# A change to a kernel

A Trainium2 kernel in Tile for eight cores. Each change is traced through the code before it is run; then its result is given, and at the end why.

## The inputs

From the reference program:

~~~python
D_MODEL = 1024
BATCH = 1
SEQ = 1024
DEPTH = 1
CHUNK = 64
Q_BLOCK = 128
HEAD_DIM = 64
MIX_WIDTH = D_MODEL
A_WIDTH = MIX_WIDTH // 2
B_WIDTH = MIX_WIDTH - A_WIDTH
A_HEADS = A_WIDTH // HEAD_DIM
B_HEADS = B_WIDTH // HEAD_DIM
KV_LATENT = 128
IDX_HEADS = 4
IDX_DIM = 32
TOPK_MAX = 256
NUM_BUCKETS = 32
MAX_DISTANCE = 128
ROPE_BASE = 10000.0
RMS_EPS = 1e-6
GN_EPS = 1e-5
FFN_HIDDEN = ((-(-(8 * D_MODEL) // 3) + 255) // 256) * 256
IN_SIZES = [A_WIDTH, KV_LATENT, IDX_HEADS * IDX_DIM, IDX_DIM, IDX_HEADS,
            B_WIDTH, B_WIDTH, B_WIDTH, B_WIDTH]
IN_WIDTH = sum(IN_SIZES)
IN_OFFSETS = [int(o) for o in np.cumsum(IN_SIZES)[:-1]]
kernel_name = "hybrid_dsa_retention_chunk_causal"
_drawn_inputs = setup_float32
def setup_float32(seed: int = 0) -> dict:
    key = jax.random.key(0)
    ks = jax.random.split(key, 20)
    f32 = jnp.float32
    def nrm(k, shape, fan_in):
        return jax.random.normal(k, shape, f32) * fan_in ** -0.5
    def gain(k, shape):
        return 1.0 + 0.02 * jax.random.normal(k, shape, f32)
    return {
        "x": jax.random.normal(ks[0], (BATCH, SEQ, D_MODEL), f32),
        "norm1_w": gain(ks[1], (DEPTH, D_MODEL)),
        "w_in": nrm(ks[2], (DEPTH, D_MODEL, IN_WIDTH), D_MODEL),
        "q_norm_w": gain(ks[3], (DEPTH, HEAD_DIM)),
        "k_norm_w": gain(ks[4], (DEPTH, HEAD_DIM)),
        "kv_norm_w": gain(ks[5], (DEPTH, KV_LATENT)),
        "w_uk": nrm(ks[6], (DEPTH, KV_LATENT, HEAD_DIM), KV_LATENT),
        "w_uv": nrm(ks[7], (DEPTH, KV_LATENT, HEAD_DIM), KV_LATENT),
        "rel_bias": 0.1 * jax.random.normal(ks[8], (NUM_BUCKETS, A_HEADS), f32),
        "ret_gn_w": gain(ks[9], (DEPTH, B_WIDTH)),
        "ret_gn_b": 0.02 * jax.random.normal(ks[10], (DEPTH, B_WIDTH), f32),
        "w_out": nrm(ks[11], (DEPTH, MIX_WIDTH, D_MODEL), MIX_WIDTH),
        "norm2_w": gain(ks[12], (DEPTH, D_MODEL)),
        "w_gate": nrm(ks[13], (DEPTH, D_MODEL, FFN_HIDDEN), D_MODEL),
        "w_up": nrm(ks[14], (DEPTH, D_MODEL, FFN_HIDDEN), D_MODEL),
        "w_down": nrm(ks[15], (DEPTH, FFN_HIDDEN, D_MODEL), FFN_HIDDEN),
    }
def setup_float32(seed=0):
    import zlib
    import numpy as np
    out = dict(_drawn_inputs(seed))
    spreads = {}
    factors = {'q_norm_w': 8.0,
     'k_norm_w': 8.0,
     'kv_norm_w': 8.0,
     'rel_bias': 8.0,
     'ret_gn_w': 31.586,
     'ret_gn_b': 29.857,
     'norm2_w': 13.065}
    for name, (base, spread) in spreads.items():
        noise = np.random.default_rng([zlib.crc32(name.encode()), seed]).standard_normal(out[name].shape)
        drawn = base * np.exp(spread * noise) if base else spread * noise
        out[name] = __import__('jax').numpy.asarray(drawn.astype(out[name].dtype))
    for name, factor in factors.items():
        out[name] = (out[name] * factor).astype(out[name].dtype)
    return out
def setup_inputs():
    return {k: jnp.asarray(v).astype(jnp.bfloat16) for k, v in setup_float32(0).items()}
~~~

## The kernel

This version passes the check below.

~~~python
import numpy as np
import ml_dtypes
import concourse.bass as bass
import concourse.tile as tile
from concourse import mybir
A = mybir.AluOpType
F = mybir.ActivationFunctionType
AX = mybir.AxisListType
f32 = mybir.dt.float32
bf16 = mybir.dt.bfloat16
RG = [list(range(8))]
EPS = 1e-6
GN_EPS = 1e-5
NEG = -1.0e30
BAD = -1.0e9
RAMP = 0.9e-24
NPASS = 9
NF = 2816
def input_shard_spec():
    return {"x": (None, ("core_a", "core_b", "hbm"), None)}
def _tables():
    p = np.arange(128)
    lg = np.log1p(-(2.0 ** (-5.0 - np.arange(8))))
    t = np.arange(1024)
    inv = 10000.0 ** (-np.arange(32) / 32.0)
    ang = (t[:, None].astype(np.float32) * inv[None].astype(np.float32)).astype(np.float64)
    per = np.zeros((1024, 144), np.float32)
    per[:, 0:32] = np.cos(ang)
    per[:, 32:64] = np.sin(ang)
    n = (t // 64 + 1) * 64
    p64 = np.where(n > 256, 1.0 / np.maximum(n - 256, 1), 1.0)
    g = 0.25 / n
    z = np.zeros(1024)
    per[:, 132:136] = np.stack([-g, g * 1e21, 1.01 / 256 + 2.02 * g, 0.505 / 256 - 0.01 * g], 1)
    per[:, 136:140] = np.stack([g, -g * 1e21, -1.01 * p64 - 2.02 * g, 0.505 * p64 + 0.01 * g], 1)
    per[:, 140:144] = np.stack([z - 1e-10, z + 1e11, z + 2.02e-10, z - 1e-12], 1)
    for r in range(8):
        for r2 in range(r):
            for pr in range(4):
                h = 2 * pr + p // 64
                per[r * 128:(r + 1) * 128, 68 + r2 * 4 + pr] = np.exp(128.0 * (r - 1 - r2) * lg[h])
    per[:, 100:108] = np.exp((127 - (t % 128))[:, None] * lg[None]) / 8.0
    per[:, 124:132] = np.where(n > 256, 0.5, 99.0)[:, None] - np.arange(8)[None]
    base = np.zeros((8, 128, 1024), np.float32)
    c = np.arange(1024)
    for r in range(8):
        base[r] = -c[None] * RAMP
        base[r][:, c < (7 - r) * 128] = BAD
        base[r][:64, 960:] = BAD
    ident = np.eye(128)
    i = np.arange(128)
    D = np.zeros((128, 8, 128))
    for h in range(8):
        D[:, h] = np.where(i[None] >= p[:, None], np.exp((i[None] - p[:, None]).clip(0) * lg[h]), 0) / 8.0
    QD = np.zeros((128, 4, 128))
    for pr in range(4):
        QD[:, pr] = np.exp((i[None] + 1) * lg[2 * pr + p // 64][:, None])
    cb = np.concatenate([ident, ident[::-1], D.reshape(128, -1), QD.reshape(128, -1), np.kron(np.eye(2), np.eye(64) - 1 / 64)], 1).astype(ml_dtypes.bfloat16)
    rel = np.arange(383) - 255
    nn = np.abs(rel)
    nf = np.maximum(nn, 1).astype(np.float32)
    large = 8 + (np.log(nf / np.float32(8)) / np.float32(np.log(16.0)) * np.float32(8)).astype(np.int32)
    large = np.minimum(large, 15)
    bkt = np.where(rel > 0, 16, 0) + np.where(nn < 8, nn, large)
    oh = np.zeros((32, 768), np.float32)
    oh[bkt, np.arange(383)] += 1
    oh[15, :383] -= 1
    oh[:, 384:384 + 383] = oh[:, 382::-1]
    return per, base.reshape(1024, 1024), cb, oh.astype(ml_dtypes.bfloat16)
def kernel(tc, ins, outs):
    nc = tc.nc
    V, S, G, T, SP = nc.vector, nc.scalar, nc.gpsimd, nc.tensor, nc.sync
    per_np, base_np, cb_np, oh_np = _tables()
    per_d = nc.inline_tensor(per_np, name="t_per")
    base_d = nc.inline_tensor(base_np, name="t_base")
    cb_d = nc.inline_tensor(cb_np, name="t_cb")
    oh_d = nc.inline_tensor(oh_np, name="t_oh")
    tb_d = nc.dram_tensor("t_bias", [8, 768], bf16, kind="Internal")
    w_in = ins["w_in"][0].rearrange("(k p) n -> p k n", p=128)
    w_out = ins["w_out"][0].rearrange("(k p) n -> p k n", p=128)
    w_g = ins["w_gate"][0].rearrange("(k p) n -> p k n", p=128)
    w_u = ins["w_up"][0].rearrange("(k p) n -> p k n", p=128)
    w_d = ins["w_down"][0].rearrange("(k p) n -> p k n", p=128)
    def bvec(name, n):
        ap = ins[name]
        return bass.AP(ap.tensor if hasattr(ap, "tensor") else ap, 0, [[0, 128], [1, n]])
    def dep(a, b, sync=True):
        tc.add_manual_dep(
            a.ins, b.ins.name,
            mybir.DependencyInfo(
                mybir.DependencyClass.Sync if sync else mybir.DependencyClass.NoSync,
                mybir.DependencyReason.DATA), reason="order")
    with tc.sbuf_pool(name="wbig", bufs=1) as WP, tc.sbuf_pool(name="per", bufs=1) as P, \
            tc.sbuf_pool(name="wk", bufs=2) as K, tc.psum_pool(name="ps", bufs=1) as PS:
        def pa(name):
            return PS.tile([128, 1024], f32, name=name, tag="A", bufs=2)
        def pb(name, shape, dt=f32):
            return PS.tile(shape, dt, name=name, tag="B", bufs=2)
        def pr_(name, shape, dt=f32):
            return PS.tile(shape, dt, name=name, tag="R", bufs=2)
        NT = [(0, 512), (512, 1024), (1024, 1536), (1536, 2048), (2048, 2560), (2560, 2816)]
        U0 = 45632
        O0 = U0 + 45056
        WIN = WP.tile([128, 8, 2852], bf16, name="WIN", offset=0)
        WOUT = WP.tile([128, 8, 1024], bf16, name="WOUT", offset=O0)
        WU = [WP.tile([128, 8, b - a], bf16, name="WU%d" % i, offset=U0 + i * 8192) for i, (a, b) in enumerate(NT)]
        WG = [WP.tile([128, 8, b - a], bf16, name="WG%d" % i, offset=i * 8192) for i, (a, b) in enumerate(NT)]
        WDA = [WP.tile([128, 16, 256], bf16, name="WDA%d" % c, offset=(c // 2) * 8192 + (U0 if c % 2 else 0)) for c in range(4)]
        WDB = [WP.tile([128, 6, 256], bf16, name="WDB%d" % c, offset=16384 + (c % 2) * 3072 + (U0 if c // 2 else 0)) for c in range(4)]
        LB = WP.tile([128, 8, 1024], bf16, name="LB", offset=U0 + 24576)
        PC = [(0, 256), (256, 512), (512, 768), (768, 1024)]
        EVO = [WP.tile([128, 8, b - a], bf16, name="EVO%d" % i, offset=O0 + a * 16) for i, (a, b) in enumerate(PC)]
        with tc.manual_schedule(engines={mybir.EngineType.PE, mybir.EngineType.Activation, mybir.EngineType.DVE, mybir.EngineType.Pool}):
            def rsq(out, in0, add, tmp, n=1):
                V.tensor_scalar(out=tmp, in0=in0, scalar1=add, scalar2=None, op0=A.add)
                G.tensor_tensor(out=out, in0=tmp, in1=mh[:, 0:n], op=A.pow)
            last = [None]
            def ld(out, in_, gate=None):
                d = SP.dma_start(out=out, in_=in_)
                if last[0] is not None:
                    dep(d, last[0], False)
                if gate is not None:
                    dep(d, gate)
                last[0] = d
                return d
            def ldw(src, a, b, gate=None):
                return ld(WIN[:, :, a:b], src[:, :, a:b], gate)
            x = P.tile([128, 1024], bf16, name="x")
            ld(x[:], ins["x"][0])
            cb = P.tile([128, 1920], bf16, name="cb")
            cbi = P.tile([128, 128], bf16, name="cbi")
            S.dma_start(out=cbi[:], in_=cb_d[:, 0:128])
            vec = P.tile([8, 128], bf16, name="vec")
            vec2 = P.tile([9, 128], bf16, name="vec2")
            ld(vec[0:8, :], ins["norm1_w"][0].rearrange("(k p) -> k p", p=128))
            S.dma_start(out=vec2[0:8, :], in_=ins["norm2_w"][0].rearrange("(k p) -> k p", p=128))
            S.dma_start(out=vec2[8:9, :], in_=ins["kv_norm_w"][0:1, :])
            wz = K.tile([128, 512], bf16, name="wz", tag="pe")
            V.memset(wz[:], 0.0)
            mh = P.tile([128, 8], f32, name="mh")
            V.memset(mh[:], -0.5)
            act0 = P.tile([128, 1], f32, name="act0")
            S.activation(out=act0[:], in_=mh[:, 0:1], func=F.Exp)
            ldw(w_in, 512, 804)
            wkv = P.tile([128, 128], bf16, name="wkv")
            ld(wkv[:, 0:64], ins["w_uk"][0])
            ld(wkv[:, 64:128], ins["w_uv"][0])
            pid_sp = SP.partition_id()
            per = P.tile([128, 144], f32, name="per")
            ld(per[:], per_d[bass.ds(pid_sp * 128, 128), :])
            base = K.tile([128, 1024], f32, name="base", tag="sc")
            ld(base[:], base_d[bass.ds(pid_sp * 128, 128), :])
            ldw(w_in, 0, 512)
            knw = P.tile([128, 64], bf16, name="knw")
            ld(knw[:], bvec("k_norm_w", 64))
            rb = P.tile([32, 8], bf16, name="rb")
            ld(rb[:], ins["rel_bias"][:, :])
            oh = K.tile([32, 768], bf16, name="oh", tag="zf2")
            ld(oh[:], oh_d[:, :])
            qnw = P.tile([128, 64], bf16, name="qnw")
            ld(qnw[:], bvec("q_norm_w", 64))
            ld(WIN[:, 0:2, 1316:1828], w_in[:, 0:2, 1316:1828])
            ident = cbi[:]
            flip = cb[:, 128:256]
            Dt = cb[:, 256:1280]
            QDt = cb[:, 1280:1792]
            Ct = cb[:, 1792:1920]
            EVIK = P.tile([96, 15, 128], bf16, name="EVIK", tag="evik")
            EVK = P.tile([128, 15, 194], bf16, name="EVK", tag="evk")
            EVU = P.tile([128, 8, 256], bf16, name="EVU", tag="evu")
            ones = P.tile([128, 128], bf16, name="ones")
            G.memset(EVIK[:, 0:7, :], 0.0)
            G.memset(EVK[:, 0:7, :], 0.0)
            col1 = tc.collective(replica_groups=RG, shared_outs=[EVIK[:], EVK[:]], sems=2)
            cc = col1.__enter__()
            skv = P.tile([128, 194], bf16, name="skv")
            kaug = P.tile([128, 128], bf16, name="kaug")
            qaug = P.tile([128, 8, 128], bf16, name="qaug")
            V.memset(skv[:, 192:194], 1.0)
            V.memset(kaug[:, 0:1], 1.0)
            V.memset(ones[:], 1.0)
            V.memset(qaug[:, :, 0:1], 0.0)
            pid_v = V.partition_id()
            pid_g = G.partition_id()
            pid0 = P.tile([128, 1], f32, name="pid0")
            V.tensor_copy(out=pid0[:], in_=mh[:, bass.ds(pid_v, 1)])
            tt = P.tile([128, 2 * NPASS + 2], f32, name="tt")
            ab = P.tile([128, 2 * NPASS + 2], f32, name="ab")
            pm2 = P.tile([128, 2 * NPASS], f32, name="pm2")
            for k in range(NPASS):
                w = 2.0 ** -(k + 2)
                V.memset(pm2[:, 2 * k:2 * k + 1], w if k < NPASS - 1 else 2 * w)
                V.memset(pm2[:, 2 * k + 1:2 * k + 2], -w if k < NPASS - 1 else 0.0)
            pwz = pr_("pwz", [128, 512])
            for i in range(8):
                T.matmul(pwz[:], lhsT=wz[:, 0:128], rhs=wz[:], start=True, stop=True)
            junk = K.tile([128, 1024], bf16, name="junk", tag="junk", bufs=1)
            st = P.tile([128, 64], f32, name="st")
            S.activation(out=junk[:], in_=x[:], func=F.Square, scale=1.0 / 32, accum_out=st[:, 0:1])
            rstd = st[:, 1:2]
            epsv = st[:, 2:3]
            rsq(rstd, st[:, 0:1], EPS, st[:, 12:13])
            V.tensor_scalar(out=epsv, in0=st[:, 0:1], scalar1=EPS, scalar2=EPS, op0=A.add, op1=A.mult)
            pvec = pr_("pvec", [128, 8], bf16)
            T.transpose(pvec[:], vec[:], ident[0:8, 0:8])
            nv = P.tile([128, 8], f32, name="nv")
            V.tensor_copy(out=nv[:], in_=pvec[:])
            pxt = [pb("pxt%d" % c, [128, 4, 128], bf16) for c in range(2)]
            for k in range(8):
                T.transpose(pxt[k // 4][:, k % 4, :], x[:, k * 128:(k + 1) * 128], ident)
            for i in range(5):
                T.matmul(pwz[:], lhsT=wz[:, 0:128], rhs=wz[:], start=True, stop=True)
            hi = [P.tile([128, 2, 128], bf16, name="hi%d" % k) for k in range(4)]
            lo = [P.tile([128, 2, 128], bf16, name="lo%d" % k) for k in range(4)]
            xtfs = [K.tile([128, 2, 128], f32, name="xtf%d" % k, tag=("rt1", "rt2")[k % 2]) for k in range(4)]
            def x_scale(k):
                V.tensor_tensor(out=xtfs[k][:], in0=pxt[k // 2][:, 2 * (k % 2):2 * (k % 2) + 2, :],
                                in1=nv[:, 2 * k:2 * k + 2].unsqueeze(2).to_broadcast([128, 2, 128]), op=A.mult)
                S.copy(out=hi[k][:], in_=xtfs[k][:])
            def x_low(k, e):
                e.tensor_tensor(out=lo[k][:], in0=xtfs[k][:], in1=hi[k][:], op=A.subtract)
            x_scale(0)
            x_scale(1)
            x_scale(2)
            x_low(0, V)
            x_low(1, G)
            x_scale(3)
            x_low(2, V)
            x_low(3, G)
            def xs(k, both=True):
                return ([hi[k // 2][:, k % 2, :], lo[k // 2][:, k % 2, :]] if both else [hi[k // 2][:, k % 2, :]])
            pvec2 = pb("pvec2", [128, 9], bf16)
            T.transpose(pvec2[:], vec2[:], ident[0:9, 0:9])
            nv2 = P.tile([128, 9], f32, name="nv2")
            V.tensor_copy(out=nv2[:], in_=pvec2[:])
            pct = pr_("pct", [128, 128])
            zi = pb("zi", [128, 164])
            for k in range(8):
                for i, src in enumerate(xs(k)):
                    fl = dict(start=(k == 0 and i == 0), stop=(k == 7 and i == 1))
                    T.matmul(pct[:], lhsT=WIN[:, k, 512:640], rhs=src, **fl)
                    T.matmul(zi[:], lhsT=src, rhs=WIN[:, k, 640:804], **fl)
            ikaug = P.tile([128, 96], bf16, name="ikaug")
            S.activation(out=ikaug[:, 0:64].rearrange("p (a b) -> p a b", a=2), in_=zi[:, 128:160].unsqueeze(1).to_broadcast([128, 2, 32]),
                         func=F.Copy, scale=rstd)
            cth = P.tile([128, 2, 128], bf16, name="cth")
            S.activation(out=cth[:, 0, :], in_=pct[:], func=F.Copy, scale=nv2[:, 8:9])
            V.scalar_tensor_tensor(out=ikaug[:, 64:96], in0=zi[:, 128:160], scalar=rstd, in1=ikaug[:, 0:32], op0=A.mult, op1=A.subtract)
            V.scalar_tensor_tensor(out=cth[:, 1, :], in0=pct[:], scalar=nv2[:, 8:9], in1=cth[:, 0, :], op0=A.mult, op1=A.subtract)
            csq = P.tile([128, 128], bf16, name="csq")
            S.activation(out=csq[:], in_=pct[:], func=F.Square, scale=128.0 ** -0.5)
            ziq = P.tile([128, 164], f32, name="ziq")
            S.copy(out=ziq[:], in_=zi[:])
            iqaug = P.tile([128, 4, 96], bf16, name="iqaug")
            iqv = ziq[:, 0:128].rearrange("p (h d) -> p h d", h=4)
            S.copy(out=iqaug[:, :, 0:32], in_=iqv)
            S.copy(out=iqaug[:, :, 64:96], in_=iqv)
            pwf = pa("pwf")
            def warm(n):
                for i in range(n):
                    T.matmul(pwf[:, 0:512], lhsT=wz[:, 0:128], rhs=wz[:], start=True, stop=True)
            warm(3)
            pik = pr_("pik", [96, 128], bf16)
            T.transpose(pik[:], ikaug[:], ident)
            warm(1)
            sik = P.tile([96, 128], bf16, name="sik")
            V.tensor_copy(out=sik[:], in_=pik[:])
            s0, s1_ = cc.sems
            i0 = cc.remote_dma_broadcast_einops(EVIK[:, 7:15, :], sik[:], remote_sem=s0, repeat="R p f -> S p R f")
            trig0 = cc.last_trigger
            cc.wait_inc(s0, i0, acquire=[EVIK[:]])
            pkv = pr_("pkv", [128, 132])
            T.matmul(pkv[:, 128:129], lhsT=csq[:], rhs=ones[:, 0:1], start=True, stop=True)
            T.matmul(pkv[:, 0:128], lhsT=cth[:, 0, :], rhs=wkv[:], start=True, stop=False)
            T.matmul(pkv[:, 0:128], lhsT=cth[:, 1, :], rhs=wkv[:], start=False, stop=True)
            V.tensor_scalar(out=st[:, 4:5], in0=pkv[:, 128:129], scalar1=epsv, scalar2=EPS, op0=A.add, op1=A.mult)
            S.activation(out=junk[:, 128:192], in_=pkv[:, 0:64], func=F.Square, scale=0.125, accum_out=st[:, 6:7])
            rsq(st[:, 8:9], st[:, 6:7], st[:, 4:5], st[:, 14:15])
            rsq(st[:, 5:6], pkv[:, 128:129], epsv, st[:, 13:14])
            V.tensor_tensor(out=iqaug[:, :, 32:64], in0=iqv, in1=iqaug[:, :, 0:32], op=A.subtract)
            def zmm(ps, a, b, both, ks=range(8)):
                for k in ks:
                    l = xs(k, both)
                    for i, src in enumerate(l):
                        T.matmul(ps, lhsT=src, rhs=WIN[:, k, a:b], start=(k == 0 and i == 0), stop=(k == 7 and i == len(l) - 1))
            warm(2)
            zq = pr_("zq", [128, 512])[:]
            zmm(zq, 0, 512, True, range(0, 2))
            piq = pb("piq", [96, 4, 128], bf16)
            for h in range(4):
                T.transpose(piq[:, h, :], iqaug[:, h, :], ident)
            kq = P.tile([128, 64], f32, name="kq")
            V.scalar_tensor_tensor(out=kq[:], in0=knw[:], scalar=0.125, in1=qnw[:], op0=A.mult, op1=A.mult)
            V.scalar_tensor_tensor(out=kaug[:, 1:65], in0=pkv[:, 0:64], scalar=st[:, 8:9], in1=kq[:], op0=A.mult, op1=A.mult)
            V.scalar_tensor_tensor(out=kaug[:, 65:128], in0=pkv[:, 0:63], scalar=st[:, 8:9], in1=kq[:, 0:63], op0=A.mult, op1=A.mult)
            iqT = P.tile([96, 4, 128], bf16, name="iqT", tag="iqT")
            S.copy(out=iqT[:], in_=piq[:])
            S.activation(out=skv[:, 128:192], in_=pkv[:, 64:128], func=F.Copy, scale=st[:, 5:6])
            ikw = P.tile([96, 8, 128], bf16, name="ikw", tag="ikw")
            V.tensor_copy(out=ikw[:], in_=EVIK[:, bass.ds(pid_v, 8), :])
            iw = ziq[:, 160:164]
            iwp = P.tile([128, 8], f32, name="iwp")
            V.tensor_scalar(out=iwp[:, 0:4], in0=iw, scalar1=0.0, scalar2=None, op0=A.max)
            V.tensor_scalar(out=iwp[:, 4:8], in0=iw, scalar1=0.0, scalar2=None, op0=A.min)
            sT_ = K.tile([8, 768], bf16, name="sT_", tag="zf2")
            def bias_row(a):
                pt = pb("ptb", [8, 384])
                T.matmul(pt[:], lhsT=rb[:], rhs=oh[:, a:a + 384], start=True, stop=True)
                S.copy(out=sT_[:, a:a + 384], in_=pt[:])
            def mult(e, out, in0, in1):
                e.tensor_tensor(out=out, in0=in0, in1=in1, op=A.mult)
            kw = P.tile([128, 8, 128], bf16, name="kw")
            vw = P.tile([128, 8, 66], bf16, name="vw", tag="vw")
            kwf = kw[:].rearrange("p a b -> p (a b)")
            ikwf = ikw[:].rearrange("p a b -> p (a b)")
            ss = P.tile([128, 64], f32, name="ss")
            qs = P.tile([128, 24], f32, name="qs")
            qs2 = P.tile([128, 8], f32, name="qs2")
            junk2_ = P.tile([128, 256], bf16, name="junk2_")
            rh = P.tile([128, 1], f32, name="rh")
            cos = P.tile([128, 96], f32, name="cos")
            V.tensor_scalar(out=cos[:, 0:32], in0=per[:, 0:32], scalar1=rstd, scalar2=None, op0=A.mult)
            V.tensor_scalar(out=cos[:, 32:64], in0=per[:, 32:64], scalar1=rstd, scalar2=-1.0, op0=A.mult, op1=A.mult)
            V.tensor_scalar(out=cos[:, 64:96], in0=per[:, 32:64], scalar1=rstd, scalar2=None, op0=A.mult)
            V.tensor_scalar(out=rh[:], in0=rstd, scalar1=0.5, scalar2=None, op0=A.mult)
            scs = [base]
            rls = []
            def score_mm(h):
                pd = pa("pd")
                for c in range(2):
                    T.matmul(pd[:, c * 512:(c + 1) * 512], lhsT=iqT[:, h, :], rhs=ikwf[:, c * 512:(c + 1) * 512], start=True, stop=True)
                rl = K.tile([128, 1024], f32, name="rl", tag="f4")
                S.activation(out=rl[:], in_=pd[:], func=F.Relu, accum_out=st[:, 16 + h:17 + h])
                rls.append(rl)
            def score_acc(h):
                s2t = K.tile([128, 1024], f32, name="s2t", tag="sc")
                V.scalar_tensor_tensor(out=s2t[:], in0=rls[h][:], scalar=iw[:, h:h + 1], in1=scs[-1][:], op0=A.mult, op1=A.add)
                scs.append(s2t)
            warm(3)
            score_mm(0)
            score_mm(1)
            zmm(zq, 0, 512, True, range(2, 5))
            score_acc(0)
            score_mm(2)
            bias_row(0)
            bias_row(384)
            pkt = pr_("pkt", [128, 128], bf16)
            T.transpose(pkt[:], kaug[:], ident)
            zmm(zq, 0, 512, True, range(5, 6))
            kbl = ld(WIN[:, 2:8, 1316:1828], w_in[:, 2:8, 1316:1828], trig0)
            vbl = ldw(w_in, 1828, 2340, trig0)
            ld(tb_d[:, :], sT_[:])
            cbl = ld(cb[:], cb_d[:, :], kbl)
            BQ = P.tile([128, 8, 256], bf16, name="BQ")
            BQl = ld(BQ[:], bass.AP(tb_d[:, :].tensor, 0, [[1, 128], [768, 8], [1, 256]]))
            qbl = ldw(w_in, 804, 1316, vbl)
            gnw = P.tile([128, 512], bf16, name="gnw", tag="gnw")
            ld(gnw[:], bvec("ret_gn_w", 512))
            gnb = P.tile([128, 512], bf16, name="gnb", tag="gnb")
            ld(gnb[:], bvec("ret_gn_b", 512))
            gbl = ldw(w_in, 2340, 2852, cbl)
            score_acc(1)
            score_mm(3)
            zmm(zq, 0, 512, True, range(6, 8))
            V.tensor_copy(out=skv[:, 0:128], in_=pkt[:])
            i1 = cc.remote_dma_broadcast_einops(EVK[:, 7:15, :], skv[:], remote_sem=s1_, repeat="R p f -> S p R f")
            trig1 = cc.last_trigger
            cc.wait_inc(s1_, i1, acquire=[EVK[:]])
            col1.__exit__(None, None, None)
            col2 = tc.collective(replica_groups=RG, shared_outs=[EVU[:]], sems=1)
            cc2 = col2.__enter__()
            for h in range(8):
                S.activation(out=junk2_[:, 0:64], in_=zq[:, h * 64:h * 64 + 64], func=F.Square, scale=0.125, accum_out=qs2[:, h:h + 1])
            zqf = K.tile([128, 512], f32, name="zqf", tag="zf")
            S.copy(out=zqf[:], in_=zq)
            score_acc(2)
            prev = [qbl, gbl]
            def ldc(out, in_):
                prev.append(ld(out, in_, prev[-2]))
            for k in (0, 2, 4, 6):
                ldc(WOUT[:, k:k + 2, :], w_out[:, k:k + 2, :])
            ldc(WU[0][:, 0:4, :], w_u[:, 0:4, 0:512])
            ldc(WU[0][:, 4:8, :], w_u[:, 4:8, 0:512])
            V.scalar_tensor_tensor(out=ss[:, 0:4], in0=st[:, 16:20], scalar=1.0, in1=iwp[:, 0:4], op0=A.mult, op1=A.mult, accum_out=ss[:, 8:9])
            V.scalar_tensor_tensor(out=ss[:, 4:8], in0=st[:, 16:20], scalar=1.0, in1=iwp[:, 4:8], op0=A.mult, op1=A.mult, accum_out=ss[:, 9:10])
            score_acc(3)
            V.tensor_scalar(out=qs[:, 8:16], in0=qs2[:], scalar1=epsv, scalar2=None, op0=A.add)
            G.tensor_tensor(out=qs[:, 16:24], in0=qs[:, 8:16], in1=mh[:, 0:8], op=A.pow)
            sc = scs[-1]
            V.scalar_tensor_tensor(out=ss[:, 10:14], in0=per[:, 132:136], scalar=ss[:, 8:9], in1=per[:, 140:144], op0=A.mult, op1=A.add)
            V.scalar_tensor_tensor(out=ss[:, 14:18], in0=per[:, 136:140], scalar=ss[:, 9:10], in1=ss[:, 10:14], op0=A.mult, op1=A.add)
            zk = pr_("zk", [128, 512])
            zmm(zk[:], 1316, 1828, False)
            zkf = K.tile([128, 512], f32, name="zkf", tag="zk")
            S.copy(out=zkf[:], in_=zk[:])
            zvt = pr_("zvt", [128, 4, 128])
            for j in range(4):
                for k in range(8):
                    T.matmul(zvt[:, j, :], lhsT=WIN[:, k, 1828 + j * 128:1956 + j * 128], rhs=xs(k, False)[0], start=(k == 0), stop=(k == 7))
            q1 = K.tile([128, 8, 64], f32, name="q1", tag="zf")
            mult(G, q1[:], zqf[:].rearrange("p (h d) -> p h d", h=8), qs[:, 16:24].unsqueeze(2).to_broadcast([128, 8, 64]))
            S.copy(out=qaug[:, :, 1:65], in_=q1[:])
            G.tensor_tensor(out=qaug[:, :, 65:128], in0=q1[:, :, 0:63], in1=qaug[:, :, 1:64], op=A.subtract)
            G.tensor_copy(out=kw[:], in_=EVK[:, bass.ds(pid_g, 8), 0:128])
            ng, gk, wid, mid = (ss[:, 14 + i:15 + i] for i in range(4))
            invw, nmid, nmid1 = (ss[:, 18 + i:19 + i] for i in range(3))
            V.reciprocal(out=invw, in_=wid)
            u = K.tile([128, 1024], f32, name="u", tag="f4")
            V.tensor_scalar(out=u[:], in0=sc[:], scalar1=gk, scalar2=ng, op0=A.mult, op1=A.max)
            V.scalar_tensor_tensor(out=nmid, in0=mid, scalar=-1.0, in1=invw, op0=A.mult, op1=A.mult)
            sp = K.tile([128, 1024], f32, name="sp", tag="sc")
            V.scalar_tensor_tensor(out=sp[:], in0=u[:], scalar=0.0, in1=sc[:], op0=A.min, op1=A.add)
            V.tensor_scalar(out=nmid1, in0=nmid, scalar1=1.0, scalar2=None, op0=A.add)
            s16 = P.tile([128, 1024], bf16, name="s16", tag="s16")
            V.tensor_scalar(out=s16[:], in0=sp[:], scalar1=invw, scalar2=nmid, op0=A.mult, op1=A.add)
            nsp = K.tile([128, 1024], f32, name="nsp", tag="f4")
            def rot(zsrc, dst, e):
                zz = zsrc.rearrange("p (h t d) -> p h t d", h=8, t=2)
                t1 = K.tile([128, 512], f32, name="t1", tag="zf2")
                t2 = K.tile([128, 512], f32, name="t2", tag="zf2")
                mult(e, t1[:].rearrange("p (a d) -> p a d", d=32), zsrc.rearrange("p (a d) -> p a d", d=32),
                     cos[:, 0:32].unsqueeze(1).to_broadcast([128, 16, 32]))
                mult(e, t2[:].rearrange("p (h t d) -> p h t d", h=8, t=2), zz[:, :, ::-1, :],
                     cos[:, 32:96].rearrange("p (t d) -> p t d", t=2).unsqueeze(1).to_broadcast([128, 8, 2, 32]))
                e.tensor_tensor(out=dst, in0=t1[:], in1=t2[:], op=A.add)
            def raw(h):
                pl = pa("pl")
                for c in range(2):
                    T.matmul(pl[:, c * 512:(c + 1) * 512], lhsT=qT[h][:], rhs=kwf[:, c * 512:(c + 1) * 512], start=True, stop=(c == 0))
                T.matmul(pl[:, 768:1024], lhsT=flip, rhs=BQ[:, h, :], start=False, stop=True)
                S.copy(out=LB[:, h, :], in_=pl[:])
            zvb = P.tile([128, 4, 128], bf16, name="zvb", tag="qdT")
            S.copy(out=zvb[:], in_=zvt[:])
            pvr = pr_("pvr", [128, 512])
            for j in range(4):
                T.matmul(pvr[:, j * 128:(j + 1) * 128], lhsT=zvb[:, j, :], rhs=Ct, start=True, stop=True)
            vr = P.tile([128, 512], bf16, name="vr", tag="vr")
            S.activation(out=vr[:], in_=pvr[:], func=F.Copy, scale=rstd)
            qT = [P.tile([128, 128], bf16, name="qT%d" % i, tag="qT%d" % i) for i in range(8)]
            pqt = pb("pqt", [128, 8, 128], bf16)
            for h in range(8):
                T.transpose(pqt[:, h, :], qaug[:, h, :], ident)
            for i in range(8):
                S.copy(out=qT[i][:], in_=pqt[:, i, :])
            krb = P.tile([128, 512], bf16, name="krb", tag="krb")
            rot(zkf[:], krb[:], G)
            kdec = P.tile([128, 512], bf16, name="kdec", tag="kdec")
            mult(G, kdec[:].rearrange("p (h d) -> p h d", h=8), krb[:].rearrange("p (h d) -> p h d", h=8),
                 per[:, 100:108].unsqueeze(2).to_broadcast([128, 8, 64]))
            G.tensor_copy(out=vw[:], in_=EVK[:, bass.ds(pid_g, 8), 128:194])
            raw(0)
            raw(1)
            zqb = pr_("zqb", [128, 512])
            zmm(zqb[:], 804, 1316, False, range(0, 4))
            S.activation(out=nsp[:], in_=sp[:], func=F.Identity, scale=invw, bias=nmid1)
            raw(2)
            zmm(zqb[:], 804, 1316, False, range(4, 8))
            zqbf = K.tile([128, 512], f32, name="zqbf", tag="zk")
            S.copy(out=zqbf[:], in_=zqb[:])
            ob = P.tile([128, 512], bf16, name="ob", tag="ob")
            qrb = P.tile([128, 512], bf16, name="qrb", tag="qrb")
            rot(zqbf[:], qrb[:], G)
            raw(3)
            pu = pr_("pu", [128, 4, 128])
            for pr in range(4):
                T.matmul(pu[:, pr, :], lhsT=kdec[:, pr * 128:(pr + 1) * 128], rhs=vr[:, pr * 128:(pr + 1) * 128], start=True, stop=True)
            su = P.tile([128, 4, 64], bf16, name="su")
            S.copy(out=su[0:64], in_=pu[0:64, :, 0:64])
            S.copy(out=su[64:128], in_=pu[64:128, :, 64:128])
            i2 = cc2.remote_dma_broadcast_einops(EVU[:], su[:].rearrange("p a b -> p (a b)"), remote_sem=cc2.sems[0], repeat="R p f -> S p R f")
            trig2 = cc2.last_trigger
            cc2.wait_inc(cc2.sems[0], i2, acquire=[EVU[:]])
            col2.__exit__(None, None, None)
            raw(4)
            zg = pr_("zg", [128, 512])
            zmm(zg[:], 2340, 2852, False, range(0, 4))
            raw(5)
            raw(6)
            raw(7)
            zmm(zg[:], 2340, 2852, False, range(4, 8))
            for i in (1, 2):
                ld(WU[i][:], w_u[:, :, NT[i][0]:NT[i][1]])
            for i in (0, 1, 2, 3, 4):
                ld(WG[i][:], w_g[:, :, NT[i][0]:NT[i][1]])
            mjunk = P.tile([128, 1024], bf16, name="mjunk", tag="mjunk")
            for k in range(NPASS):
                t = tt[:, k - 1:k] if k else 0.0
                c = st[:, 32 + k:33 + k]
                V.tensor_scalar(out=mjunk[:], in0=s16[:], scalar1=t, scalar2=-255.5, op0=A.is_ge, op1=A.add, accum_out=c)
                if k:
                    pair = ab[:, 2 * k:2 * k + 2]
                    V.tensor_tensor(out=pair, in0=pm2[:, 2 * k:2 * k + 2], in1=t.to_broadcast([128, 2]), op=A.add)
                else:
                    pair = pm2[:, 0:2]
                V.scalar_tensor_tensor(out=tt[:, k:k + 1], in0=c, scalar=pair[:, 0:1], in1=pair[:, 1:2], op0=A.min, op1=A.max)
            cc_ = st[:, 32:32 + NPASS]
            hi_t = tt[:, NPASS - 1:NPASS]
            pen = ss[:, 24:24 + NPASS]
            V.tensor_scalar(out=pen, in0=cc_, scalar1=0.0, scalar2=-2000.0, op0=A.is_ge, op1=A.mult)
            ms = K.tile([128, 1024], f32, name="ms", tag="sc")
            V.scalar_tensor_tensor(out=ms[:], in0=s16[:], scalar=hi_t, in1=nsp[:], op0=A.is_lt, op1=A.mult)
            V.tensor_tensor_reduce(out=ss[:, 36:36 + NPASS], in0=cc_, in1=pen, scale=1.0, scalar=-6.5, op0=A.add, op1=A.max, accum_out=ss[:, 22:23])
            mx8 = P.tile([128, 8], f32, name="mx8")
            V.max(out=mx8[:], in_=ms[:])
            oj = P.tile([128, 8], f32, name="oj")
            V.scalar_tensor_tensor(out=oj[:], in0=per[:, 124:132], scalar=ss[:, 22:23], in1=mx8[:], op0=A.is_equal, op1=A.mult, accum_out=ss[:, 23:24])
            mneg = P.tile([128, 1024], bf16, name="mneg")
            V.tensor_scalar(out=mneg[:], in0=nsp[:], scalar1=ss[:, 23:24], scalar2=NEG, op0=A.is_le, op1=A.mult)
            oa = P.tile([128, 512], bf16, name="oa")
            nmx = P.tile([128, 8], bf16, name="nmx")
            gs = P.tile([128, 40], f32, name="gs")
            pes, pos = [], []
            def rowmax(hs):
                for h in hs:
                    lj = K.tile([128, 1024], bf16, name="lj", tag="junk", bufs=1)
                    V.tensor_tensor_reduce(out=lj[:], in0=LB[:, h, :], in1=mneg[:], scale=1.0, scalar=-3.0e38, op0=A.add, op1=A.max, accum_out=st[:, 48 + h:49 + h])
                h0 = hs[0]
                V.tensor_scalar(out=nmx[:, h0:h0 + len(hs)], in0=st[:, 48 + h0:48 + h0 + len(hs)], scalar1=-1.0, scalar2=None, op0=A.mult)
            def rowset(hs):
                pm = (pb if hs[0] == 0 else pr_)("pm", [1, 2, 128])
                for i, h in enumerate(hs):
                    T.matmul(pm[:, i, :], lhsT=nmx[:, h:h + 1], rhs=ident, start=True, stop=True)
                for i, h in enumerate(hs):
                    S.copy(out=qT[h][0:1, :], in_=pm[:, i, :])
            pps = []
            def lmm(h):
                pp = pa("pp")
                for s in range(8):
                    ps = pp[:, s * 128:(s + 1) * 128]
                    T.matmul(ps, lhsT=mneg[:, s * 128:(s + 1) * 128], rhs=ident, start=True, stop=False)
                    if s >= 6:
                        T.matmul(ps, lhsT=BQ[:, h, (s - 6) * 128:(s - 5) * 128], rhs=flip, start=False, stop=False)
                    T.matmul(ps, lhsT=kw[:, s, :], rhs=qT[h][:], start=False, stop=True)
                pps.append(pp)
            def lexp(h):
                pe = K.tile([128, 8, 128], bf16, name="pe", tag="pe")
                S.activation(out=pe[:].rearrange("p a b -> p (a b)"), in_=pps[h][:], func=F.Exp)
                pes.append(pe)
            def pv(h):
                if h % 4 == 0:
                    pos.append(pb("po", [128, 4, 65]))
                for s in range(8):
                    T.matmul(pos[-1][:, h % 4, :], lhsT=pes[h][:, s, :], rhs=vw[:, s, 0:65], start=(s == 0), stop=(s == 7))
            def norm_o(g):
                po = pos[g]
                rc = K.tile([128, 4], f32, name="rc", tag="rc")
                V.reciprocal(out=rc[:], in_=po[:, :, 64])
                V.tensor_tensor(out=oa[:, g * 256:(g + 1) * 256].rearrange("p (h d) -> p h d", h=4), in0=po[:, :, 0:64],
                                in1=rc[:].unsqueeze(2).to_broadcast([128, 4, 64]), op=A.mult)
            swu = P.tile([128, 7, 4, 64], bf16, name="swu", tag="evik")
            mult(G, swu[:], EVU[:, 0:7, :].rearrange("p r (a e) -> p r a e", a=4),
                 per[:, 68:96].rearrange("p (r a) -> p r a", r=7).unsqueeze(3).to_broadcast([128, 7, 4, 64]))
            ST = P.tile([128, 16, 128], bf16, name="ST", tag="evk")
            sTf, sTr = ST[:, 0:8, :], ST[:, 8:16, :]
            def ret_scores(i):
                prs = pr_("prs%d" % i, [128, 4, 128])
                for pr in range(4):
                    sl = slice(64 * i, 64 * i + 64)
                    T.matmul(prs[:, pr, :], lhsT=kqT[sl, pr, :], rhs=kqT[sl, 4 + pr, :], start=True, stop=True)
                S.copy(out=sTf.rearrange("p (a b) c -> p a b c", b=2)[:, :, i, :], in_=prs[:])
            rowmax([0])
            rowmax([1])
            rowmax([2, 3])
            rowmax([4, 5])
            rowmax([6, 7])
            ptk = pb("ptk", [128, 8, 128], bf16)
            for pr in range(4):
                T.transpose(ptk[:, pr, :], krb[:, pr * 128:(pr + 1) * 128], ident)
                T.transpose(ptk[:, 4 + pr, :], qrb[:, pr * 128:(pr + 1) * 128], ident)
            pwe = pa("pwe")[:, 0:512]
            for i in range(4):
                T.matmul(pwe, lhsT=ident, rhs=WOUT[:, 0, 0:512], start=True, stop=True)
            th = K.tile([128, 512], f32, name="th", tag="zf2")
            S.activation(out=th[:], in_=zg[:], func=F.Tanh, scale=rh[:])
            zgh = K.tile([128, 512], f32, name="zgh", tag="zf2")
            S.activation(out=zgh[:], in_=zg[:], func=F.Copy, scale=rh[:])
            kqT = P.tile([128, 8, 128], bf16, name="kqT", tag="ikw")
            S.copy(out=kqT[:], in_=ptk[:])
            qdT = P.tile([128, 4, 128], bf16, name="qdT", tag="qdT")
            mult(G, qdT[:], kqT[:, 4:8, :], QDt.rearrange("p (a b) -> p a b", a=4))
            rowset([0])
            ret_scores(0)
            lmm(0)
            rowset([1])
            lexp(0)
            ret_scores(1)
            mult(G, sTr, sTf, Dt.rearrange("p (a c) -> p a c", c=128))
            sg = K.tile([128, 512], f32, name="sg", tag="zk")
            mult(G, sg[:], th[:], zgh[:])
            sg2 = K.tile([128, 512], f32, name="sg2", tag="zk")
            G.tensor_tensor(out=sg2[:], in0=sg[:], in1=zgh[:], op=A.add)
            sgw = K.tile([128, 512], f32, name="sgw", tag="zf2")
            mult(G, sgw[:], sg2[:], gnw[:])
            sgb = K.tile([128, 512], f32, name="sgb", tag="zf2")
            mult(G, sgb[:], sg2[:], gnb[:])
            lmm(1)
            rowset([2, 3])
            lexp(1)
            pv(0)
            lmm(2)
            lexp(2)
            pv(1)
            pst = pr_("pst", [128, 256])
            for r in range(7):
                T.matmul(pst[:], lhsT=ident, rhs=swu[:, r, :, :].rearrange("p a e -> p (a e)"), start=(r == 0), stop=(r == 6))
            stt = P.tile([128, 4, 64], bf16, name="stt")
            S.copy(out=stt[:].rearrange("p a e -> p (a e)"), in_=pst[:])
            lmm(3)
            rowset([4, 5])
            lexp(3)
            pv(2)
            ys = P.tile([128, 8, 64], f32, name="ys", tag="evu")
            ysq = K.tile([128, 8, 64], f32, name="ysq", tag="zf")
            for i in range(2):
                pys = pr_("py%d" % i, [128, 4, 64])
                sl = slice(64 * i, 64 * i + 64)
                for pr in range(4):
                    hh = 2 * pr + i
                    T.matmul(pys[:, pr, :], lhsT=sTr[:, hh, :], rhs=vr[:, hh * 64:(hh + 1) * 64], start=True, stop=False)
                    T.matmul(pys[:, pr, :], lhsT=qdT[sl, pr, :], rhs=stt[sl, pr, :], start=False, stop=True)
                S.copy(out=ys[:].rearrange("p (a b) e -> p a b e", b=2)[:, :, i, :], in_=pys[:])
                S.activation(out=ysq[:].rearrange("p (a b) e -> p a b e", b=2)[:, :, i, :], in_=pys[:], func=F.Square, scale=0.125)
            lmm(4)
            lexp(4)
            pv(3)
            V.tensor_reduce(out=gs[:, 16:24], in_=ysq[:], axis=AX.X, op=A.add)
            rsq(gs[:, 32:40], gs[:, 16:24], GN_EPS, gs[:, 24:32], 8)
            norm_o(0)
            ysg = K.tile([128, 512], f32, name="ysg", tag="zf")
            mult(V, ysg[:], ys[:].rearrange("p a b -> p (a b)"), sgw[:])
            lmm(5)
            rowset([6, 7])
            lexp(5)
            oT = [P.tile([128, 4, 128], bf16, name="oT%d" % c, tag="oT%d" % c) for c in range(2)]
            def o_tr(src, c, k0, n, e=None):
                pt = pr_("pot", [128, n, 128], bf16)
                for k in range(n):
                    T.transpose(pt[:, k, :], src[:, (k0 + k) * 128:(k0 + k + 1) * 128], ident)
                (e.tensor_copy if e else S.copy)(out=oT[c][:, k0:k0 + n, :], in_=pt[:])
            pv(4)
            o_tr(oa, 0, 0, 2)
            y2 = K.tile([128, 512], f32, name="y2", tag="zf")
            mult(V, y2[:].rearrange("p (a b) -> p a b", a=8), ysg[:].rearrange("p (a b) -> p a b", a=8),
                 gs[:, 32:40].unsqueeze(2).to_broadcast([128, 8, 64]))
            V.tensor_tensor(out=ob[:], in0=y2[:], in1=sgb[:], op=A.add)
            lmm(6)
            lexp(6)
            pv(5)
            o_tr(ob, 1, 0, 4, V)
            lmm(7)
            lexp(7)
            px = [pb("px0", [128, 512]), pr_("px1", [128, 512])]
            def pxm(c, kk, first=False, last=False):
                for k in kk:
                    T.matmul(px[c][:], lhsT=oT[k // 4][:, k % 4, :], rhs=WOUT[:, k, c * 512:(c + 1) * 512],
                             start=(first and k == kk[0]), stop=(last and k == kk[-1]))
            pv(6)
            for c in range(2):
                T.matmul(px[c][:], lhsT=ident, rhs=x[:, c * 512:(c + 1) * 512], start=True, stop=False)
            pxm(0, (0, 1, 4, 5))
            pv(7)
            pxm(0, (6, 7))
            norm_o(1)
            pxm(1, (0, 1, 4, 5, 6))
            o_tr(oa, 0, 2, 2, V)
            pxm(1, (7,))
            pxm(0, (2, 3), last=True)
            pxm(1, (2, 3), last=True)
            for i in (3, 4):
                ld(WU[i][:], w_u[:, :, NT[i][0]:NT[i][1]])
            ld(WG[5][:], w_g[:, :, NT[5][0]:NT[5][1]])
            ld(WU[5][:], w_u[:, :, NT[5][0]:NT[5][1]])
            x2 = K.tile([128, 1024], f32, name="x2", tag="sc")
            x2b = P.tile([128, 1024], bf16, name="x2b", tag="s16")
            hT = [P.tile([128, 4, 128], bf16, name="hT%d" % c, tag=("gnb", "vw")[c]) for c in range(2)]
            px2 = []
            for c in range(2):
                sl = slice(c * 512, (c + 1) * 512)
                (V.tensor_copy if c else S.copy)(out=x2b[:, sl], in_=px[c][:])
                px2.append((pb if c else pr_)("px2", [128, 4, 128], bf16))
                for k in range(4):
                    T.transpose(px2[c][:, k, :], x2b[:, (4 * c + k) * 128:(4 * c + k + 1) * 128], ident)
            for c in range(2):
                V.tensor_tensor(out=hT[c][:], in0=px2[c][:], in1=nv2[:, 4 * c:4 * c + 4].unsqueeze(2).to_broadcast([128, 4, 128]), op=A.mult)
            junk2 = K.tile([128, 1024], bf16, name="junk2", tag="junk", bufs=1)
            S.activation(out=junk2[:], in_=x2b[:], func=F.Square, scale=1.0 / 32, accum_out=st[:, 9:10])
            rstd2 = st[:, 11:12]
            rsq(rstd2, st[:, 9:10], EPS, st[:, 15:16])
            for c in range(2):
                S.copy(out=x2[:, c * 512:(c + 1) * 512], in_=px[c][:])
            aT = [P.tile([128, 4, 128], bf16, name="aT%d" % i, tag=("krb", "kdec", "vr", "qdT", "iqT", "gnw")[i]) for i in range(6)]
            for i, (a, b) in enumerate(NT):
                n = b - a
                nb = n // 128
                pg = pb("pg", [128, 4, 128])
                pup = pr_("pup", [128, 4, 128])
                for ps, w in ((pg, WG), (pup, WU)):
                    for j in range(nb):
                        for k in range(8):
                            T.matmul(ps[:, j, :], lhsT=w[i][:, k, j * 128:(j + 1) * 128], rhs=hT[k // 4][:, k % 4, :], start=(k == 0), stop=(k == 7))
                if i == 0:
                    dg = K.tile([128, 2, 128], bf16, name="dg", tag="rt1")
                    V.tensor_scalar(out=dg[:, 0, :], in0=ident, scalar1=rstd2, scalar2=None, op0=A.mult)
                    V.scalar_tensor_tensor(out=dg[:, 1, :], in0=ident, scalar=rstd2, in1=dg[:, 0, :], op0=A.mult, op1=A.subtract)
                    pR = PS.tile([128, 128], f32, name="pR", tag="A", bufs=2)
                    for j in range(2):
                        T.matmul(pR[:], lhsT=ones[:], rhs=dg[:, j, :], start=(j == 0), stop=(j == 1))
                    R = P.tile([128, 128], f32, name="R")
                    V.tensor_copy(out=R[:], in_=pR[:])
                Rb = R[:].unsqueeze(1).to_broadcast([128, nb, 128])
                g1 = K.tile([128, 4, 128], f32, name="g1", tag="zf")
                V.tensor_tensor(out=g1[:, 0:nb, :], in0=pg[:, 0:nb, :], in1=Rb, op=A.mult)
                sl_ = K.tile([128, 4, 128], f32, name="sl_", tag="zf2")
                S.activation(out=sl_[:, 0:nb, :], in_=g1[:, 0:nb, :], func=F.Silu)
                slr = K.tile([128, 4, 128], f32, name="slr", tag="zk")
                G.tensor_tensor(out=slr[:, 0:nb, :], in0=sl_[:, 0:nb, :], in1=Rb, op=A.mult)
                V.tensor_tensor(out=aT[i][:, 0:nb, :], in0=pup[:, 0:nb, :], in1=slr[:, 0:nb, :], op=A.mult)
            for c, (a, b) in enumerate(PC):
                ld(WDA[c][:], w_d[:, 0:16, a:b])
                ld(WDB[c][:], w_d[:, 16:22, a:b])
            fin = [P.tile([128, b - a], bf16, name="fin%d" % i, tag=("ob", "fin1", "fin2", "fin3")[i]) for i, (a, b) in enumerate(PC)]
            pf = [PS.tile([128, b - a], f32, name="pf%d" % i, tag=("A", "A", "B", "R")[i], bufs=2) for i, (a, b) in enumerate(PC)]
            for i, (a, b) in enumerate(PC):
                for k in range(22):
                    T.matmul(pf[i][:], lhsT=aT[k // 4][:, k % 4, :], rhs=(WDA[i][:, k, :] if k < 16 else WDB[i][:, k - 16, :]), start=(k == 0), stop=(k == 21))
                V.tensor_tensor(out=fin[i][:], in0=pf[i][:], in1=x2[:, a:b], op=A.add)
            ov = outs[0][0].rearrange("(r p) f -> p r f", p=128)
            with tc.collective(replica_groups=RG, shared_outs=[e[:] for e in EVO], sems=len(PC)) as cc:
                for i, (a, b) in enumerate(PC):
                    inc = cc.remote_dma_broadcast_einops(EVO[i][:], fin[i][:], remote_sem=cc.sems[i], repeat="R p f -> S p R f")
                    cc.wait_inc(cc.sems[i], inc, acquire=[EVO[i][:]])
            for i, (a, b) in enumerate(PC):
                (SP if i % 2 == 0 else S).dma_start(out=ov[:, :, a:b], in_=EVO[i][:])
~~~

## The check

Each version is built for the chip and then run in the instruction-level simulator with its race detector on. The run must end, and the outputs must be finite and agree with the reference within bounds. A version can fail by a data race, a semaphore race, a deadlock, NaN or inf, wrong values, a read of memory that it has not written, or a refusal by the build. The simulator fills memory that was never written with NaN and refuses most reads of bytes that still belong to an earlier tile. Tile gives a tile its slot at its first write; tiles of one tag take their slots in the order in which the code first writes them, while other ready work may be reordered; a deadlock over slots is found when the kernel is built.

## Change 1, to the kernel above

~~~diff
--- before.py
+++ after.py
@@ -3,6 +3,7 @@
 import concourse.bass as bass
 import concourse.tile as tile
 from concourse import mybir
+from concourse.libnrt import PhysicalAddress, get_dma_mask_from_physical, logical_to_physical_core_id
 A = mybir.AluOpType
 F = mybir.ActivationFunctionType
 AX = mybir.AxisListType
@@ -67,6 +68,12 @@
     oh[15, :383] -= 1
     oh[:, 384:384 + 383] = oh[:, 382::-1]
     return per, base.reshape(1024, 1024), cb, oh.astype(ml_dtypes.bfloat16)
+def _route(logical, phys, node):
+    rank = logical % 8
+    on = [logical_to_physical_core_id(logical - rank + r, node, trn_type="TRN2") for r in range(8)]
+    assert on[rank] == phys
+    masks = [get_dma_mask_from_physical(p, on[0]) for p in on]
+    return rank, PhysicalAddress.from_phys(on[0], node_id=node), masks[rank], sum(bin(m).count("1") for m in masks)
 def kernel(tc, ins, outs):
     nc = tc.nc
     V, S, G, T, SP = nc.vector, nc.scalar, nc.gpsimd, nc.tensor, nc.sync
@@ -726,8 +733,13 @@
                 V.tensor_tensor(out=fin[i][:], in0=pf[i][:], in1=x2[:, a:b], op=A.add)
             ov = outs[0][0].rearrange("(r p) f -> p r f", p=128)
             with tc.collective(replica_groups=RG, shared_outs=[e[:] for e in EVO], sems=len(PC)) as cc:
-                for i, (a, b) in enumerate(PC):
-                    inc = cc.remote_dma_broadcast_einops(EVO[i][:], fin[i][:], remote_sem=cc.sems[i], repeat="R p f -> S p R f")
-                    cc.wait_inc(cc.sems[i], inc, acquire=[EVO[i][:]])
-            for i, (a, b) in enumerate(PC):
-                (SP if i % 2 == 0 else S).dma_start(out=ov[:, :, a:b], in_=EVO[i][:])
+                for arm in tc.SwitchCoreId([mybir.EngineType.Pool, mybir.EngineType.SP], n=256):
+                    rank, dst, mask, total = _route(arm.logical, arm.pa.phys, arm.node_id_4)
+                    for i in range(len(PC)):
+                        cc.remote_dma(EVO[i][:, rank, :], fin[i][:], remote_sem=cc.sems[i], pid=dst.pnc, routing_id=dst.rid,
+                                      dma_engine_mask=mask)
+                        if rank == 0:
+                            cc.wait_inc(cc.sems[i], total, acquire=[EVO[i][:]])
+                    if rank == 0:
+                        for i, (a, b) in enumerate(PC):
+                            SP.dma_start(out=ov[:, :, a:b], in_=EVO[i][:])
~~~

### Trace

1. Hunks in order.
 - Import: three names from `concourse.libnrt`.
 - `_route(logical, phys, node)`: returns the rank, the physical address of the group's core 0, this rank's DMA engine mask, and a sum of mask bit counts.
 - Tail: four `remote_dma_broadcast_einops` calls and four waits on every core become four `remote_dma` calls per core into rank 0's `EVO[i][:, rank, :]`. The waits and stores sit under `if rank == 0`, inside `tc.SwitchCoreId([Pool, SP], n=256)`. Touched: `EVO[0..3]`, `fin[0..3]`, `cc.sems[0..3]`, `ov`. No PSUM bank and no pool tag changes. The stores that alternated between SP and Activation are all on SP and stand inside the collective.

2. Names. `mybir` was imported before, and `_route` uses only its arguments and the new import. Each arm assigns `rank, dst, mask, total` before use, and `ov` stands above the `with`. The inner `with ... as cc` rebinds `cc`; the earlier collective `col1` has exited and `col2` used `cc2`. Loop name `a, b` in the store loop is from `PC`. Nothing is unbound.

3. `_route` by hand. For logical 0, `rank` is 0, the list covers 0..7, and `on[0]` is the destination. For logical 5, `rank` is 5, `logical - rank + r` again covers 0..7, and `masks[5]` describes the route from `on[5]` to `on[0]`. For logical 255, `rank` is 7 and the list covers 248..255, so that group targets its own core 248. `RG` has one group of eight, so arms 0 to 7 are the ones that an eight-core run takes. All senders name the same destination as the arm in which rank 0 waits.

4. Shapes. `EVO[i]` is [128, 8, 256] bf16, 4096 bytes per partition. `EVO[i][:, rank, :]` is [128, 256], and `fin[i]` is [128, 256] bf16. Rank 0 fills bytes 0–511 of each partition's row, rank 3 bytes 1536–2047, rank 7 bytes 3584–4095. Eight disjoint slices cover the 4096 bytes. `ov[:, :, a:b]` with `(r p) f -> p r f` has the matching [128, 8, 256]. In the old call, `S p R f` placed rank R at the same middle index. The partition dimension is dim 0 on both sides, so the addressing is legal, and no dtype changes.

5. Does every byte that rank 0 reads get written? `EVO[0]` lies at `O0 + 0`, `EVO[3]` at `O0 + 12288`, and together they span the 16384 bytes of `WOUT`. Each slice i receives one write from each of ranks 0 to 7, rank 0's own included, since its `remote_dma` is not under the condition. No slice is left unfilled.

6. Could a peer write into rank 0's `EVO` while `WOUT` is still being read there? The last `WOUT` reads are `pxm(0, (2, 3), last=True)` and `pxm(1, (2, 3), last=True)`. The `EVO` tiles remain in `shared_outs`, and a collective has ready signals for which its peers wait. The same declaration guards the point-to-point form. How `remote_dma` consumes the ready signal is not in the printed lines; nothing in them removes it.

7. Semaphore counts. Each of the eight cores issues one `remote_dma` on `cc.sems[i]`, all to rank 0. Each participating DMA engine's last descriptor posts a strongly ordered +1 after its data, as the Trainium skill states for completion counts. With a mask per sender, the sum of `bin(m).count("1")` over eight masks is eight transfers' worth of one increment per engine. Could the increment per transfer be something other than the mask's bit count, which would hang or release early? The builder's rule for a masked transfer is not printed. The sum is formed from all eight sources, so the arithmetic is consistent with one +1 per selected engine.

8. Can two in-flight column pieces share a count? Piece i uses `cc.sems[i]` only, four separate semaphores for four pieces. The wait asks for the whole total, so all eight contributions are required; an early contribution of piece 1 cannot fill piece 0. On ranks 1 to 7 these semaphores receive nothing and no line waits on them.

9. Deadlock. Rank 0's order is send 0, wait 0, send 1, wait 1, send 2, wait 2, send 3, wait 3, stores. If the wait stalls the sending queue, send 1 waits for the peers' slice 0. Peers issue sends 0 to 3 with no wait on data from rank 0, so slice 0 arrives and rank 0 advances; likewise for 1, 2 and 3. No edge leads back from a peer to a later send of rank 0.

10. Switch engines. The list names Pool and SP. The stores in the arm are all on `SP`, so no Activation instruction is placed in an arm from which Activation is absent. A plain bf16 SBUF-to-DRAM copy is legal on SP. The moved store reads `EVO[i]` after `wait_inc(..., acquire=[EVO[i][:]])` in the same arm, which closes the read side.

11. `fin[i]` readiness. `V.tensor_tensor(out=fin[i][:], in0=pf[i][:], ...)` precedes the block. A conditional block is one scheduling unit, so the first send may be delayed until all four `fin` tiles exist. That costs overlap and adds no unordered access.

12. The outputs on ranks 1 to 7. Before, every core executed `dma_start(out=ov...)`; now only rank 0 does. If the comparison reads each core's own copy, seven copies are never written, and the simulator's NaN fill would appear there. Which copies are compared is in no printed line, and no kernel line reads `outs` afterwards. The gather is whole on rank 0, so one copy is complete. This stays a risk, not a demonstrated fault.

13. Weighing. No race, count mismatch, unfilled slice or cycle follows from the printed lines. Two open dependencies are the collection of the output from rank 0 alone, which would end in NaN, and the masked increment count, which would end in a hang or an early release. The riskiest new access is the SP store of `EVO[i]` on rank 0; `cc.wait_inc(cc.sems[i], total, acquire=[EVO[i][:]])` closes it. The version is expected to pass, with the unwritten outputs on the other seven cores as the likeliest way to be wrong.

Verdict before the run: it passes the check (chance of passing: 60 in 100).

### Result

The version passed the check.

## Why change 1 passed

A near version read memory that it had not written, or went out of bounds:

~~~text
concourse.bass_interp.WorkerFailure: Worker process crashed during simulation: 2 (exit code 1), 3 (exit code 1), 4 (exit code 1), 5 (exit code 1), 6 (exit code 1), 7 (exit code 1), 8 (exit code 1)
Worker 2 raised RuntimeError: Attempt to read data for sbuf tensor EVO0_129 (id: 29) accessed memory that's potentially conflicting with
- WOUT_107 (line 112, id: 7)
(The other workers' errors are in this exception's `raised`, and on stderr.)
~~~

From that version to this one:

~~~diff
--- before.py
+++ after.py
@@ -734,5 +734,5 @@
             ov = outs[0][0].rearrange("(r p) f -> p r f", p=128)
             with tc.collective(replica_groups=RG, shared_outs=[e[:] for e in EVO], sems=len(PC)) as cc:
-                for arm in tc.SwitchCoreId([mybir.EngineType.Pool], n=256):
+                for arm in tc.SwitchCoreId([mybir.EngineType.Pool, mybir.EngineType.SP], n=256):
                     rank, dst, mask, total = _route(arm.logical, arm.pa.phys, arm.node_id_4)
                     for i in range(len(PC)):
@@ -741,4 +741,5 @@
                         if rank == 0:
                             cc.wait_inc(cc.sems[i], total, acquire=[EVO[i][:]])
-            for i, (a, b) in enumerate(PC):
-                (SP if i % 2 == 0 else S).dma_start(out=ov[:, :, a:b], in_=EVO[i][:])
+                    if rank == 0:
+                        for i, (a, b) in enumerate(PC):
+                            SP.dma_start(out=ov[:, :, a:b], in_=EVO[i][:])
~~~

The easiest place to break is the read of `EVO[i]`. Only rank 0 receives data now, so only the rank 0 arm announces a count, and only reads behind that count may touch the tile. The line that keeps this right is `if rank == 0:` around `SP.dma_start(out=ov[:, :, a:b], in_=EVO[i][:])`, inside the arm that also holds `cc.wait_inc(cc.sems[i], total, acquire=[EVO[i][:]])`. By default a wait declaration executes nothing by itself; a later read of the acquired buffer, here in the same arm, waits for that arm's `total`.

The near version kept the stores after the collective, on every core, and listed only Pool in the switch. Seven cores then read an `EVO` that no peer had filled. The message fits: workers 2 to 8 crashed and worker 1 is absent from the list, which is likely rank 0. Worker 2's `EVO0` read met bytes that still belonged to `WOUT`, because `EVO[0]` is placed at `O0 + a * 16` over `WOUT`. Moving the stores under the condition, and adding `mybir.EngineType.SP` to the switch so that they can be issued there, removes those reads, four stores on each of the seven cores. The pass also shows that a result stored by rank 0 alone satisfies the check. The rule comes from the message and from the settled meaning of `wait_inc`.

The trace in hindsight. The forecast was right. Step 10 decided it: the store stands in the arm after `acquire=[EVO[i][:]]`. The trace tied rank 0's read to its wait but never said that unconditional stores would read unfilled `EVO` over `WOUT` on the other seven cores.

Step 9 is false where it says "send 0, wait 0, send 1, wait 1": `wait_inc` executes nothing and holds no engine by default, so the four sends do not wait between each other. Its conclusion of no cycle stands. Step 8 is false where it says that on ranks 1 to 7 the semaphores "receive nothing": no peer adds to them, but the join after the arms pads their counts up to rank 0's total, and the end of the kernel waits for every announced count. In the near version that padding let the stores after the join go ahead on those cores although no data had arrived.

Step 7's masked count and step 6's ready signal rested on unprinted builder behaviour; step 12 left open which copies are compared. The pass settles steps 7 and 12 for the checker, and shows no race in step 6. Behaviour on a chip: not run.

To carry over. When an all-core exchange becomes a gather to one core, check that every read of the gathered buffer is confined to the core that receives it and follows that arm's wait declaration, especially where the buffer overlays an older tile.
